# A change to a kernel

A Trainium2 kernel in Tile. Each change is traced through the code before it is run; then its result is given, and at the end why.

## The inputs

From the reference program:

~~~python
D_MODEL = 2048
BATCH = 1
SEQ = 512
DEPTH = 1
N_MIXERS = 2
GRID_W = 64
N_HEADS = 16
HEAD_DIM = D_MODEL // N_HEADS
WIN_H_MAX = 8
WIN_W = 16
CONV_WIDTH = 31
D_FF = 4 * D_MODEL
N_CONV_LAYERS = (DEPTH + N_MIXERS - 1) // N_MIXERS
N_NA_LAYERS = DEPTH // N_MIXERS
NORM_EPS = 1e-5
kernel_name = "hybrid_conformer_natten_encoder"
_drawn_inputs = setup_inputs
def setup_inputs(seed: int = 0) -> dict:
    key = jax.random.key(seed)
    ks = jax.random.split(key, 24)
    def nrm(k, shape, scale):
        return jax.random.normal(k, shape, jnp.float32) * scale
    d = D_MODEL
    return {
        "x": nrm(ks[0], (BATCH, SEQ, d), 1.0),
        "norm_mix_g": 1.0 + nrm(ks[1], (DEPTH, d), 0.02),
        "norm_ffn_g": 1.0 + nrm(ks[2], (DEPTH, d), 0.02),
        "final_norm_g": 1.0 + nrm(ks[3], (d,), 0.02),
        "conv_w_pw1": nrm(ks[4], (N_CONV_LAYERS, d, 2 * d), d ** -0.5),
        "conv_b_pw1": nrm(ks[5], (N_CONV_LAYERS, 2 * d), 0.02),
        "conv_w_dw": nrm(ks[6], (N_CONV_LAYERS, CONV_WIDTH, d), CONV_WIDTH ** -0.5),
        "conv_b_dw": nrm(ks[7], (N_CONV_LAYERS, d), 0.02),
        "conv_ln_g": 1.0 + nrm(ks[8], (N_CONV_LAYERS, d), 0.02),
        "conv_ln_b": nrm(ks[9], (N_CONV_LAYERS, d), 0.02),
        "conv_w_pw2": nrm(ks[10], (N_CONV_LAYERS, d, d), d ** -0.5),
        "conv_b_pw2": nrm(ks[11], (N_CONV_LAYERS, d), 0.02),
        "na_w_qkv": nrm(ks[12], (N_NA_LAYERS, d, 3 * d), d ** -0.5),
        "na_b_qkv": nrm(ks[13], (N_NA_LAYERS, 3 * d), 0.02),
        "na_rpb": nrm(ks[14], (N_NA_LAYERS, N_HEADS, 2 * WIN_H_MAX - 1, 2 * WIN_W - 1), 0.1),
        "na_w_o": nrm(ks[15], (N_NA_LAYERS, d, d), d ** -0.5),
        "na_b_o": nrm(ks[16], (N_NA_LAYERS, d), 0.02),
        "ffn_w_up": nrm(ks[17], (DEPTH, d, D_FF), d ** -0.5),
        "ffn_w_down": nrm(ks[18], (DEPTH, D_FF, d), D_FF ** -0.5),
    }
def setup_inputs(seed=0):
    import zlib
    import numpy as np
    out = dict(_drawn_inputs(seed))
    spreads = {}
    factors = {'norm_mix_g': 4.394,
     'norm_ffn_g': 3.32,
     'final_norm_g': 8.683,
     'conv_b_pw1': 4.394,
     'conv_ln_g': 4.199,
     'conv_ln_b': 4.88,
     'conv_b_pw2': 3.203,
     'conv_b_dw': 7.13}
    for name, (base, spread) in spreads.items():
        noise = np.random.default_rng([zlib.crc32(name.encode()), seed]).standard_normal(out[name].shape)
        drawn = base * np.exp(spread * noise) if base else spread * noise
        out[name] = __import__('jax').numpy.asarray(drawn.astype(out[name].dtype))
    for name, factor in factors.items():
        out[name] = (out[name] * factor).astype(out[name].dtype)
    return out
~~~

## The kernel

This version passes the check below. Lines that stand in the diff are not repeated here, as marked.

~~~python
from contextlib import ExitStack
import concourse.bass as bass
import concourse.tile as tile
from concourse import mybir
from concourse.masks import make_identity
from concourse._compat import with_exitstack
F32 = mybir.dt.float32
F32R = mybir.dt.float32r
AF = mybir.ActivationFunctionType
ALU = mybir.AluOpType
PSUM = bass.MemoryType.PSUM
P = 128
T = 512
D = 2048
DFF = 8192
NK = D // P
CW = 31
HALF = CW // 2
UW = T + CW - 1
EPS = 1e-5
C_GMIX, C_GFFN, C_GFIN, C_BA, C_BG, C_BDW, C_LNG, C_LNB, C_BPW2 = (16 * i for i in range(9))
# ... lines 22 to 37 stand in the diff
def conformer_layer(ctx: ExitStack, tc: tile.TileContext, xT, vecs, wdw, w1, w2, wup, wdn, outT):
    nc = tc.nc
    const = ctx.enter_context(tc.tile_pool(name="const", bufs=1))
    acts = ctx.enter_context(tc.tile_pool(name="acts", bufs=1))
    wpool = ctx.enter_context(tc.tile_pool(name="wpool", bufs=4))
    pp = ctx.enter_context(tc.tile_pool(name="pp", bufs=1, space=PSUM))
    ctx.enter_context(tc.manual_schedule(engines={mybir.EngineType.PE}))
    vec = const.tile([P, 144], F32, name="vec")
    wd = const.tile([P, NK, CW], F32, name="wd")
    ones = const.tile([P, P], F32, name="ones")
    nc.vector.memset(ones, 1.0)
    ident = const.tile([P, P], F32, name="ident")
# ... lines 50 to 55 stand in the diff
    nc.vector.memset(mhalf, -0.5)
    def col(base, k):
        return vec[:, base + k : base + k + 1]
    pieces = []
    w1v = w1.rearrange("(k p) (s c) -> p s k c", p=P, s=2)
    for j in range(NK):
        for k in range(0, NK, 4):
            pieces.append((w1v[:, :, k : k + 4, j * P : (j + 1) * P], [P, 2, 4, P]))
    n_p1 = len(pieces)
    def wide(w, r0, c0):
        pieces.append((w[r0 : r0 + 2 * P, c0 : c0 + 512].rearrange("(k p) c -> p k c", p=P), [P, 2, 512]))
    for g in range(4):
        for k in range(0, NK, 2):
            wide(w2, k * P, g * 512)
    for c in range(DFF // FF_CHUNK):
        for g in range(FF_CHUNK // 512):
            for k in range(0, NK, 2):
                wide(wup, k * P, c * FF_CHUNK + g * 512)
        for g in range(4):
            for k in range(0, FF_CHUNK // P, 2):
                wide(wdn, c * FF_CHUNK + k * P, g * 512)
    raws, prepped = {}, {}
    state = {"raw": 0, "prep": 0}
    def fetch(upto):
        while state["raw"] < min(upto, len(pieces)):
            i = state["raw"]
            src, shape = pieces[i]
            r = wpool.tile(shape, F32, tag="wr", name=f"wr{i}")
            if len(shape) == 4:
                for s in range(2):
                    nc.sync.dma_start(out=r[:, s], in_=src[:, s])
            else:
# ... lines 88 to 109 stand in the diff
        nc.tensor.matmul(out, lhsT=wl, rhs=xh, start=False, stop=stop, **kw)
# ... lines 111 to 148 stand in the diff
    for _ in range(WARM):
        nc.tensor.matmul(warm[:, 0:P], lhsT=ones, rhs=ones, start=True, stop=True)
    xg = [ph1.tile([P, 4, T], F32, tag=f"v{g}", name=f"x{g}", bufs=1) for g in range(4)]
    def load_x(k, n):
        nc.sync.dma_start(
            out=xg[k // 4][:, k % 4 : k % 4 + n, :],
            in_=xT[k * P : (k + n) * P].rearrange("(k p) t -> p k t", p=P),
        )
    nc.scalar.dma_start(out=vec, in_=vecs)
    load_x(0, 1)
    fetch(1)
    load_x(1, 1)
    load_x(2, 2)
    load_x(4, 2)
    fetch(2)
    load_x(6, 2)
    load_x(8, 4)
    fetch(3)
    load_x(12, 4)
    fetch(4)
    nc.sync.dma_start(out=wd, in_=wdw)
    ubuf = [ph1.tile([P, UW], F32, tag=f"u{i}", name=f"u{i}", bufs=1) for i in range(3)]
    for u in ubuf:
        nc.gpsimd.memset(u[:, 0:HALF], 0.0)
        nc.gpsimd.memset(u[:, HALF + T : UW], 0.0)
    def x_of(k):
        return xg[k // 4][:, k % 4, :]
    def split_scaled(pool, tag, name, src, g):
        hi = pool.tile([P, T], F32R, tag=tag[0], name=f"{name}h", bufs=1)
        lo = pool.tile([P, T], F32R, tag=tag[1], name=f"{name}l", bufs=1)
        nc.scalar.activation(out=hi, in_=src, func=AF.Copy, scale=g)
        nc.vector.scalar_tensor_tensor(
            out=lo, in0=src, scalar=g, in1=hi.bitcast(F32), op0=ALU.mult, op1=ALU.subtract
        )
        return hi, lo
    ah, al = [None] * NK, [None] * NK
    ssp = bank("x", "ssx")
    ss = ph1.tile([P, T], F32, tag="S", name="ss", bufs=1)
    for k in range(NK):
        if k % 4 == 2 or k == 0:
            prep(min((k + 2) // 4 + 1, 4))
        ah[k], al[k] = split_scaled(acts, (f"a{2 * k}", f"a{2 * k + 1}"), f"hx{k}", x_of(k), col(C_GMIX, k))
    for k in range(NK):
        sq = ph1.tile([P, T], F32, tag=("sq", "vt", "pc")[k % 3], name=f"sqx{k}")
        eng = SQ_ENG[k]
        if eng == "A":
            nc.scalar.activation(out=sq, in_=x_of(k), func=AF.Square)
        else:
            (nc.gpsimd if eng == "P" else nc.vector).tensor_mul(out=sq, in0=x_of(k), in1=x_of(k))
        if k == 0:
            nc.vector.tensor_copy(out=ssp, in_=sq)
        else:
            nc.vector.tensor_add(out=ss if k == NK - 1 else ssp, in0=sq, in1=ssp)
    def pw1(j, t0=0, n=T, more=False, hooks=None):
        pa, pg = bank("mm", f"pa{j}_{t0}")[:, 0:n], bank("mm", f"pg{j}_{t0}")[:, 0:n]
        for k in range(0, NK, 4):
            i = 4 * j + k // 4
            prep(min(i + 4, n_p1))
            wh, wl = prepped[i] if more else prepped.pop(i)
            for kk in range(4):
                if hooks and k + kk in hooks:
                    hooks[k + kk]()
                xh, xl = ah[k + kk][:, t0 : t0 + n], al[k + kk][:, t0 : t0 + n]
                for s, b in ((0, pa), (1, pg)):
                    mm3(b, wh[:, s, kk], wl[:, s, kk], xh, xl, k + kk == 0, k + kk == NK - 1)
        return pa, pg
    vg = [None] * 4
    box = {}
    def glu(j, pa, pg, t0=0):
        n = pa.shape[1]
        tg = ph1.tile([P, T], F32, tag="tg", name=f"tg{j}_{t0}", bufs=1)[:, 0:n]
        if j < PRE:
            nc.vector.tensor_mul(out=tg, in0=pg, in1=box["rmix"])
            pg = tg
# ... lines 223 to 228 stand in the diff
            pa = ta
        nc.vector.scalar_tensor_tensor(
            out=ubuf[j % 3][:, HALF + t0 : HALF + t0 + n],
            in0=pa,
            scalar=col(C_BA, j),
            in1=tg,
# ... lines 235 to 270 stand in the diff
                scalar=wd[:, j, c : c + 1],
                in1=src,
# ... lines 273 to 289 stand in the diff
            c = CW - 1 - i
            nc.tensor.matmul(
# ... lines 292 to 298 stand in the diff
    def shift():
        box["kb"] = bank("y", "kb")
        nc.tensor.matmul(box["kb"], lhsT=nmean, rhs=vg[0][:, 0, :], start=True, stop=True)
    def sums(j):
        v = vg[j // 4][:, j % 4, :]
        if j < SHIFT_FROM:
            nc.vector.tensor_add(out=v, in0=v, in1=box["kb"])
        sq = ph1.tile([P, T], F32, tag="sq", name=f"sq{j}")
        nc.scalar.activation(out=sq, in_=v, func=AF.Square)
        box[j] = (v, sq)
        if j == NK - 2:
            return
        if j == 0:
            box["S"] = ph1.tile([P, T], F32, tag="S", name="S", bufs=1)
            box["Q"] = ph1.tile([P, T], F32, tag="Q", name="Q", bufs=1)
            nc.gpsimd.tensor_copy(out=box["S"], in_=v)
            nc.gpsimd.tensor_copy(out=box["Q"], in_=sq)
        else:
            nc.gpsimd.tensor_add(out=box["S"], in0=box["S"], in1=v)
# ... lines 318 to 327 stand in the diff
        banks = pw1(j, hooks={X_AT[1]: x_sum, X_AT[2]: x_scale} if j == X_AT[0] else None)
        if j < PRE - 1:
            held = banks
            continue
        if j == PRE - 1:
            xn = ph1.tile([P, 3, T], F32, tag="xn", name="xn", bufs=1)
            for k in range(NK):
                t = xn[:, k % 3, :]
                if k % 2:
                    nc.gpsimd.tensor_mul(out=t, in0=x_of(k), in1=box["rmix"])
                else:
                    nc.vector.tensor_mul(out=t, in0=x_of(k), in1=box["rbank"])
                ah[k], al[k] = split_scaled(acts, (f"a{2 * k}", f"a{2 * k + 1}"), f"hn{k}", t, col(C_GMIX, k))
            if PRE == 2:
                glu(0, *held)
        glu(j, *banks)
        if j == 3:
            shift()
            for i in range(2):
                sums(i)
        if j >= 1:
            conv(j - 1, POOL_TAPS[j - 1])
            if j >= 3:
                sums(j - 1)
        if j == NK - 3:
            box["dgw"] = ph1.tile([P, PE_TAPS, P], F32, tag="xn", name="dgw", bufs=1)
            for i in range(PE_TAPS):
# ... lines 355 to 450 stand in the diff
    def group(nk, rows_hi, rows_lo, hooks=None, split=0):
        n = ng["n"]
        ng["n"] += 1
        banks = box["banks"] = [bank("mm" if n % 2 == 0 else "xxxy"[m], f"g{n}_{m}") for m in range(4)]
        i0 = pi["i"]
        pi["i"] += nk // 2
# ... lines 457 to 463 stand in the diff
            tok = slice(t0, t0 + w)
            order = [(kk, m) for kk in range(2) for m in range(4)]
            if w < T:
                order = [(kk, m) for m in range(4) for kk in range(2)]
            for kk, m in order:
                k = 2 * p + kk
                c = slice(m * P, (m + 1) * P)
                mm3(
                    banks[m][:, tok],
                    wh[:, kk, c],
                    wl[:, kk, c],
                    rows_hi[k][:, tok],
                    rows_lo[k][:, tok],
                    k == 0 and t0 == 0,
                    k == nk - 1,
                    skip_group_check=split > 0,
                )
        return banks
    hT = []
    gh, gl = [], []
    Q2 = None
# ... lines 485 to 491 stand in the diff
            for i in range(4):
                t = ph2.tile([P, 4, T], F32, tag=f"h{i}", name=f"h{i}", bufs=1)
                nc.sync.dma_start(out=t, in_=xT[i * 4 * P : (i + 1) * 4 * P].rearrange("(k p) t -> p k t", p=P))
                hT.append(t)
            Q2 = ph2.tile([P, T], F32, tag="Q2", name="Q2", bufs=1)
        for m in range(4):
            k = 4 * g + m
            h = hT[g][:, m, :]
            nc.vector.scalar_tensor_tensor(
                out=h, in0=banks[m], scalar=col(C_BPW2, k), in1=h, op0=ALU.add, op1=ALU.add
            )
            if g < 3:
                hi, lo = split_scaled(ph2, (f"b{2 * k}", f"b{2 * k + 1}"), f"g{k}", h, col(C_GFFN, k))
            else:
                hi, lo = split_scaled(acts, (f"a{16 + 2 * m}", f"a{17 + 2 * m}"), f"g{k}", h, col(C_GFFN, k))
            gh.append(hi)
            gl.append(lo)
            sq = ph2.tile([P, T], F32, tag="sq", name=f"sqh{k}")
            nc.scalar.activation(out=sq, in_=h, func=AF.Square)
            if k == 0:
                nc.gpsimd.tensor_copy(out=Q2, in_=sq)
            else:
# ... lines 514 to 522 stand in the diff
    Q3 = ph2.tile([P, T], F32, tag="Q2", name="Q3", bufs=1)
    for c in range(n_chunks):
        zh, zl = [], []
        for g in range(kc // 4):
            banks = group(NK, gh, gl, ffn_hooks if c == 0 and g == 0 else None)
            for m in range(4):
                k = 4 * g + m
                t = acts.tile([P, T], F32, tag=f"a{24 + k % 3}", name=f"zt{c}_{k}")
                nc.vector.scalar_tensor_tensor(
                    out=t, in0=banks[m], scalar=0.0, in1=r2, op0=ALU.max, op1=ALU.mult
                )
                z = acts.tile([P, T], F32, tag=f"a{27 + k % 3}", name=f"z{c}_{k}")
                nc.scalar.activation(out=z, in_=t, func=AF.Square)
                hi = acts.tile([P, T], F32R, tag=f"a{2 * k}", name=f"zh{c}_{k}")
                lo = acts.tile([P, T], F32R, tag=f"a{2 * k + 1}", name=f"zl{c}_{k}")
                nc.scalar.copy(out=hi, in_=z)
                nc.vector.tensor_sub(out=lo, in0=z, in1=hi.bitcast(F32))
                zh.append(hi)
                zl.append(lo)
        for g in range(4):
            end = c == n_chunks - 1
            if end and g == 3:
                break
            banks = group(kc, zh, zl)
            for m in range(4):
                k = 4 * g + m
                h = hT[g][:, m, :]
                nc.vector.tensor_add(out=h, in0=h, in1=banks[m])
                if end:
                    sq = ph2.tile([P, T], F32, tag=f"b{k}", name=f"sqo{k}", bufs=1)
                    nc.scalar.activation(out=sq, in_=h, func=AF.Square)
                    nc.scalar.activation(out=h, in_=h, func=AF.Copy, scale=col(C_GFIN, k))
                    if k == 0:
                        nc.vector.tensor_copy(out=Q3, in_=sq)
                    else:
                        nc.vector.tensor_add(out=Q3, in0=Q3, in1=sq)
# ... lines 559 to 594 stand in the diff
    fin_sum(HT)
    fin_scale(HT)
def kernel(**inputs):
    import numpy as np
    import concourse.bacc as bacc
    from concourse.bass_utils import run_bass_kernel_spmd
    a = {k: np.asarray(v) for k, v in inputs.items()}
    def cols(v):
        return v.reshape(-1, P).T
    arrays = {
        "xT": np.ascontiguousarray(a["x"][0].T),
        "vecs": np.ascontiguousarray(
            np.concatenate(
                [
                    cols(a["norm_mix_g"][0]),
                    cols(a["norm_ffn_g"][0]),
                    cols(a["final_norm_g"]),
                    cols(a["conv_b_pw1"][0]),
                    cols(a["conv_b_dw"][0]),
                    cols(a["conv_ln_g"][0]),
                    cols(a["conv_ln_b"][0]),
                    cols(a["conv_b_pw2"][0]),
                ],
                axis=1,
            )
        ),
        "wdw": np.ascontiguousarray(a["conv_w_dw"][0].reshape(CW, NK, P).transpose(2, 1, 0)),
        "w1": np.ascontiguousarray(a["conv_w_pw1"][0]),
        "w2": np.ascontiguousarray(a["conv_w_pw2"][0]),
        "wup": np.ascontiguousarray(a["ffn_w_up"][0]),
        "wdn": np.ascontiguousarray(a["ffn_w_down"][0]),
    }
    nc = bacc.Bacc("TRN2", target_bir_lowering=False, num_devices=1)
    args = [
        nc.dram_tensor(n, v.shape, mybir.dt.from_np(v.dtype), kind="ExternalInput").ap() for n, v in arrays.items()
    ]
    out = nc.dram_tensor("outT", (D, T), F32, kind="ExternalOutput").ap()
    with tile.TileContext(nc, schedule_with_timeline_sim=True) as tc:
        conformer_layer(tc, *args, out)
    r = run_bass_kernel_spmd(nc, [arrays], core_ids=[0])
    return np.ascontiguousarray(r.results[0]["outT"].T)[None]
~~~

## The check

Each version is built for the chip and then run in the instruction-level simulator with its race detector on. The run must end, and the outputs must be finite and agree with the reference within bounds. A version can fail by a data race, a semaphore race, a deadlock, NaN or inf, wrong values, a read of memory that it has not written, or a refusal by the build. The simulator fills memory that was never written with NaN and refuses most reads of bytes that still belong to an earlier tile. Tile gives a tile its slot at its first write; tiles of one tag take their slots in the order in which the code first writes them, while other ready work may be reordered; a deadlock over slots is found when the kernel is built. The race detector takes semaphore waits and drains, with what follows from them, as order. Queue order serves between TensorE's matmuls and transposes, except in the row-tile case below; on another engine it does not order a compute instruction's write after an earlier compute instruction's read, whatever the distance. It also counts as data races, when nothing orders them, two engines on one PSUM bank and 32-partition quadrant, reads included; two matmuls from different row tiles of one tiling mode into one bank and quadrant; and two Pool instructions in which different Q7 cores both read or both write the same 16 partitions, the cores being counted from each operand's start partition. A wait on an engine's compute instruction covers its earlier compute instructions. Most reads of SBUF or PSUM bytes last written under another tensor's name are refused, padding included.

## Change 1, to the kernel above

~~~diff
--- before.py
+++ after.py
@@ -22,16 +22,16 @@
 HT = T // 2
 EDGE = HT + 16
 POOL_TAPS = [5, 6] * 7 + [9]
-LAST_POOL, LAST_PE = (7, 7), (8, 11)
+LAST_POOL, LAST_PE = (7, 7), (6, 8)
 PE_TAPS = max(LAST_PE)
 PRE = 2
 SQ_ENG = "AAPAAPAAPAAPAAPA"
 SHIFT_FROM = 4
 WARM = 12
 X_AT = (1, 2, 4)
-PE_AT = (3, 7, 9)
-LN_FIRST = 3
-LN_AT = ((0, 2), (0, 3), (HT, 0))
+PE_AT = (4, 6)
+TAIL = (3, 3, 2)
+LN_AT = ((0, 3), (HT, 0))
 FF_CHUNK = 1024
 FIN_POOL = (3, 7)
 @with_exitstack
@@ -50,6 +50,9 @@
     make_identity(nc, ident)
     tiny = const.tile([P, 1], F32, name="tiny")
     nc.scalar.activation(out=tiny, in_=ones[:, 0:1], func=AF.Sigmoid)
+    invd = const.tile([P, 2], F32, name="invd")
+    nc.vector.memset(invd[:, 0:1], 1.0 / D)
+    nc.vector.memset(invd[:, 1:2], -1.0 / D)
     nmean = const.tile([P, P], F32, name="nmean")
     nc.vector.memset(nmean, -1.0 / P)
     mhalf = const.tile([P, 4], F32, name="mhalf")
@@ -88,22 +91,33 @@
                 nc.sync.dma_start(out=r, in_=src)
             raws[i] = r
             state["raw"] += 1
+    def split_hi(i):
+        shape = pieces[i][1]
+        r = raws[i]
+        hi = wpool.tile(shape, F32R, tag="wh", name=f"wh{i}")
+        lo = wpool.tile(shape, F32R, tag="wl", name=f"wl{i}")
+        prepped[i] = (hi, lo)
+        nc.scalar.copy(out=hi, in_=r)
+    def split_lo(i, eng):
+        r = raws.pop(i)
+        hi, lo = prepped[i]
+        eng.tensor_tensor(out=lo, in0=r, in1=hi.bitcast(F32), op=ALU.subtract)
     def prep(upto):
         fetch(upto + 2)
         while state["prep"] < min(upto, len(pieces)):
             i = state["prep"]
+            state["prep"] += 1
+            if i:
+                split_hi(i)
+                split_lo(i, nc.gpsimd if 1 < i < n_p1 else nc.vector)
+                continue
             shape = pieces[i][1]
             r = raws.pop(i)
-            hi = wpool.tile(shape, F32R, tag="wh", name=f"wh{i}")
-            lo = wpool.tile(shape, F32R, tag="wl", name=f"wl{i}")
-            eng = nc.gpsimd if 1 < i < n_p1 + 2 else nc.vector
-            for sl in (slice(0, 1), slice(1, 2)) if i == 0 else (slice(0, 2),):
-                nc.scalar.copy(out=hi[:, sl], in_=r[:, sl])
-                ins = eng.tensor_tensor(out=lo[:, sl], in0=r[:, sl], in1=hi[:, sl].bitcast(F32), op=ALU.subtract)
-            if n_p1 <= i < n_p1 + 4:
-                tc.keep_in_program_order(ins)
+            hi, lo = (wpool.tile(shape, F32R, tag=t, name=f"{t}{i}") for t in ("wh", "wl"))
+            for h in range(2):
+                nc.scalar.copy(out=hi[:, h], in_=r[:, h])
+                nc.vector.tensor_tensor(out=lo[:, h], in0=r[:, h], in1=hi[:, h].bitcast(F32), op=ALU.subtract)
             prepped[i] = (hi, lo)
-            state["prep"] += 1
     def mm3(out, wh, wl, xh, xl, start, stop, **kw):
         nc.tensor.matmul(out, lhsT=wh, rhs=xh, start=start, stop=False, **kw)
         nc.tensor.matmul(out, lhsT=wh, rhs=xl, start=False, stop=False, **kw)
@@ -111,38 +125,38 @@
     banks_of = {"mm": 4, "x": 3, "y": 1}
     def bank(tag, name):
         return pp.tile([P, T], F32, tag=tag, name=name, bufs=banks_of[tag])
-    def spread(r, name, pool, out=None, tag="x"):
+    def diag(r, name, pool):
         n = r.shape[1]
-        dg = pool.tile([P, n, P], F32, tag=f"diag{n}", name=f"dg_{name}", bufs=1)
+        dg = pool.tile([P, 4, P], F32, tag="diag", name=f"dg_{name}", bufs=2 if pool is ph1 else 1)[:, 0:n]
         nc.vector.tensor_tensor(
             out=dg,
             in0=ident[:, None, :].to_broadcast([P, n, P]),
             in1=r[:, :, None].to_broadcast([P, n, P]),
             op=ALU.mult,
         )
-        if out is None:
-            out = bank(tag, f"sp_{name}")[:, 0 : n * P]
-        nc.tensor.matmul(out, lhsT=ones, rhs=dg.rearrange("p a b -> p (a b)"), start=True, stop=True)
+        return dg
+    def spread(dg, out, start=True):
+        nc.tensor.matmul(
+            out, lhsT=ones, rhs=dg.rearrange("p a b -> p (a b)"), start=start, stop=True, skip_group_check=True
+        )
         return out
-    def colsum(b, c0, parts, t0, n, first, last):
+    def colsum(b, c0, parts, t0, n, first, last, neg=0):
         for i, part in enumerate(parts):
             for t in range(n):
                 nc.tensor.matmul(
                     b[:, c0 + t : c0 + t + 1],
                     lhsT=part[:, t0 + t * P : t0 + (t + 1) * P],
-                    rhs=ones[:, 0:1],
+                    rhs=invd[:, neg : neg + 1],
                     start=first and i == 0 and t == 0,
                     stop=last and i == len(parts) - 1,
                     skip_group_check=True,
                 )
-    def rms_sum(parts, name, pool, t0=0, n=4, tag="x"):
-        b = bank(tag, f"cs_{name}")
-        colsum(b, 0, parts, t0, n, True, True)
+    def rms_scale(b, name, pool, n=4):
         ms = pool.tile([P, n], F32, tag=f"ms{n}", name=f"ms_{name}", bufs=2)
-        nc.vector.tensor_scalar(out=ms, in0=b[:, 0:n], scalar1=1.0 / D, scalar2=EPS, op0=ALU.mult, op1=ALU.add)
+        nc.vector.tensor_scalar_add(out=ms, in0=b[:, 0:n], scalar1=EPS)
         r = pool.tile([P, n], F32, tag=f"rr{n}", name=f"rr_{name}", bufs=2)
         nc.gpsimd.tensor_tensor(out=r, in0=ms, in1=mhalf[:, 0:n], op=ALU.pow)
-        return r
+        return diag(r, name, pool)
     p1 = ExitStack()
     ph1 = p1.enter_context(tc.tile_pool(name="ph1", bufs=2, reuse_waits="tile"))
     warm = bank("y", "warm")
@@ -223,6 +237,7 @@
         nc.scalar.activation(out=tg, in_=pg, func=AF.Sigmoid, bias=col(C_BG, j))
         if j == NK - 1 and t0:
             nc.scalar.activation(out=tiny, in_=tg[:, 0:1], func=AF.Silu)
+            split_hi(n_p1 + 3)
         if j < PRE:
             ta = ph1.tile([P, T], F32, tag="ta", name=f"ta{j}", bufs=1)
             nc.vector.tensor_mul(out=ta, in0=pa, in1=box["rmix"])
@@ -235,36 +250,34 @@
             op0=ALU.add,
             op1=ALU.mult,
         )
-    def conv(j, npool, t0=0, n=T, npe=0):
+    def conv_parts(j, npool, t0=0, n=T, npe=0):
         u = ubuf[j % 3][:, t0 : t0 + n + CW - 1]
-        pc = None
-        for c in range(npool):
+        vt = ph1.tile([P, T], F32, tag="vt", name=f"vt{j}_{t0}")[:, 0:n]
+        if t0 == 0:
+            box["chain"] = [bank("x", f"acc{j}_{i}") for i in range(2)]
+        chain = [b[:, t0 : t0 + n] for b in box["chain"]]
+        end = CW - npe
+        pc = []
+        def on_pool(c):
             pm = ph1.tile([P, T], F32, tag="pm", name=f"pm{j}_{t0}_{c}", bufs=3)[:, 0:n]
             if c == 0:
                 nc.scalar.activation(
                     out=pm, in_=u[:, 0:n], func=AF.Identity, scale=wd[:, j, 0:1], bias=col(C_BDW, j)
                 )
-            else:
-                nc.scalar.activation(out=pm, in_=u[:, c : c + n], func=AF.Copy, scale=wd[:, j, c : c + 1])
-            if pc is None:
-                pc = pm
-            else:
-                pn = ph1.tile([P, T], F32, tag="pc", name=f"pc{j}_{t0}_{c}")[:, 0:n]
-                nc.gpsimd.tensor_add(out=pn, in0=pc, in1=pm)
-                pc = pn
-        vt = ph1.tile([P, T], F32, tag="vt", name=f"vt{j}_{t0}")[:, 0:n]
-        if t0 == 0:
-            box["chain"] = [bank("x", f"acc{j}_{i}") for i in range(2)]
-        chain = [b[:, t0 : t0 + n] for b in box["chain"]]
-        end = CW - npe
-        for c in range(npool, end):
+                pc.append(pm)
+                return
+            nc.scalar.activation(out=pm, in_=u[:, c : c + n], func=AF.Copy, scale=wd[:, j, c : c + 1])
+            pn = ph1.tile([P, T], F32, tag="pc", name=f"pc{j}_{t0}_{c}")[:, 0:n]
+            nc.gpsimd.tensor_add(out=pn, in0=pc[-1], in1=pm)
+            pc.append(pn)
+        def on_vector(c):
             acc = chain[(c - npool) % 2]
             src = acc
             if c == npool and j >= SHIFT_FROM:
                 src = box["kb"][:, t0 : t0 + n]
             elif c < npool + 2:
                 nc.vector.tensor_scalar_mul(out=acc, in0=u[:, c : c + n], scalar1=wd[:, j, c : c + 1])
-                continue
+                return
             nc.vector.scalar_tensor_tensor(
                 out=acc if c < end - 1 else vt,
                 in0=u[:, c : c + n],
@@ -273,17 +286,19 @@
                 op0=ALU.mult,
                 op1=ALU.add,
             )
-        nc.vector.tensor_add(out=vt, in0=vt, in1=chain[(end - npool) % 2])
-        if j % 4 == 0 and t0 == 0:
+        def join():
+            nc.vector.tensor_add(out=vt, in0=vt, in1=chain[(end - npool) % 2])
+        return on_pool, on_vector, join, vt, pc
+    def conv(j, npool):
+        on_pool, on_vector, join, vt, pc = conv_parts(j, npool)
+        for c in range(npool):
+            on_pool(c)
+        for c in range(npool, CW):
+            on_vector(c)
+        join()
+        if j % 4 == 0:
             vg[j // 4] = ph1.tile([P, 4, T], F32, tag=f"v{j // 4}", name=f"v{j // 4}", bufs=1)
-        v = vg[j // 4][:, j % 4, t0 : t0 + n]
-        if j < NK - 1:
-            nc.gpsimd.tensor_add(out=v, in0=vt, in1=pc)
-            return
-        nc.vector.tensor_add(out=vt, in0=vt, in1=pc)
-        def merge():
-            nc.vector.tensor_add(out=v, in0=vt, in1=acce[:, t0 : t0 + n])
-        return merge
+        nc.gpsimd.tensor_add(out=vg[j // 4][:, j % 4], in0=vt, in1=pc[-1])
     def conv_pe(acce, t0, n, i0, i1, npe):
         u = ubuf[(NK - 1) % 3]
         for i in range(i0, i1):
@@ -292,7 +307,7 @@
                 acce[:, t0 : t0 + n],
                 lhsT=box["dgw"][:, i],
                 rhs=u[:, t0 + c : t0 + c + n],
-                start=i == 0 and t0 == 0,
+                start=i == 0,
                 stop=i == npe - 1,
                 skip_group_check=True,
             )
@@ -318,10 +333,12 @@
             nc.gpsimd.tensor_add(out=box["Q"], in0=box["Q"], in1=sq)
     def x_sum():
         with tc.high_priority():
-            box["rr"] = rms_sum([ss], "mix", ph1)
+            b = bank("x", "cs_mix")
+            colsum(b, 0, [ss], 0, 4, True, True)
+            box["dg"] = rms_scale(b, "mix", ph1)
     def x_scale():
         with tc.high_priority():
-            box["rbank"] = spread(box["rr"], "mix", ph1)
+            box["rbank"] = spread(box["dg"], bank("x", "sp_mix"))
             box["rmix"] = ph1.tile([P, T], F32, name="rmix", bufs=1)
             nc.scalar.copy(out=box["rmix"], in_=box["rbank"])
     for j in range(NK - 1):
@@ -355,96 +372,164 @@
                 c = CW - 1 - i
                 nc.scalar.activation(out=box["dgw"][:, i], in_=ident, func=AF.Copy, scale=wd[:, NK - 1, c : c + 1])
     last = NK - 1
-    halves = (0, HT)
+    halves = (slice(0, HT), slice(HT, T))
     banks_a = pw1(last, 0, EDGE, more=True)
+    fetch(n_p1 + 4)
+    state["prep"] = n_p1 + 4
     glu(last, *banks_a)
     conv(last - 1, POOL_TAPS[last - 1])
     sums(last - 1)
     banks_b = pw1(last, HT, HT)
     S, Q = box["S"], box["Q"]
-    acce = bank("x", "acce")
-    merge = conv(last, LAST_POOL[0], 0, HT, LAST_PE[0])
-    conv_pe(acce, 0, HT, 0, LAST_PE[0], LAST_PE[0])
-    merge()
-    glu(last, *(b[:, EDGE - HT : HT] for b in banks_b), EDGE)
+    ordered = {mybir.EngineType.DVE, mybir.EngineType.Activation, mybir.EngineType.Pool}
+    sqlast = ph1.tile([P, T], F32, tag="sq", name="sqlast")
+    vlast = vg[last // 4][:, last % 4]
+    mus = ph1.tile([P, T], F32, name="mus", bufs=1)
+    sh = [acts.tile([P, T], F32R, tag=f"a{2 * k}", name=f"sh{k}") for k in range(NK)]
+    sl = [acts.tile([P, T], F32R, tag=f"a{2 * k + 1}", name=f"sl{k}") for k in range(NK)]
+    st = [{}, {}]
     def ln_sums(h):
-        colsum(cols, 4 * h, [S, box[last - 1][0]], halves[h], 2, h == 0, False)
-        colsum(cols, 4 * h + 2, [Q, box[last - 1][1]], halves[h], 2, False, False)
-    def ln_stats(h):
-        t0 = halves[h]
-        vlast = vg[last // 4][:, last % 4, :]
-        if h == 0:
-            box["sql"] = ph1.tile([P, T], F32, tag="sq", name="sql")
-        sq = box["sql"]
-        nc.scalar.activation(out=sq[:, t0 : t0 + HT], in_=vlast[:, t0 : t0 + HT], func=AF.Square)
-        colsum(cols, 4 * h, [vlast], t0, 2, False, True)
-        colsum(cols, 4 * h + 2, [sq], t0, 2, False, True)
-        c = cols[:, 4 * h : 4 * h + 4]
-        m2 = ph1.tile([P, 2], F32, name=f"m2{h}", bufs=1)
-        nmu = ph1.tile([P, 2], F32, name=f"nmu{h}", bufs=1)
-        nc.vector.tensor_scalar_mul(out=nmu, in0=c[:, 0:2], scalar1=-1.0 / D)
-        nc.vector.tensor_mul(out=m2, in0=nmu, in1=nmu)
-        var = ph1.tile([P, 2], F32, name=f"var{h}", bufs=1)
-        nc.vector.scalar_tensor_tensor(
-            out=var, in0=c[:, 2:4], scalar=1.0 / D, in1=m2, op0=ALU.mult, op1=ALU.subtract
+        t0 = HT * h
+        colsum(cols, 4 * h, [S, box[last - 1][0]], t0, 2, h == 0, False, 1)
+        colsum(cols, 4 * h + 2, [Q, box[last - 1][1]], t0, 2, False, False)
+    def ln_last(h):
+        t0 = HT * h
+        colsum(cols, 4 * h, [vlast], t0, 2, False, True, 1)
+        colsum(cols, 4 * h + 2, [sqlast], t0, 2, False, True)
+    def ln_square(h):
+        nc.scalar.activation(out=sqlast[:, halves[h]], in_=vlast[:, halves[h]], func=AF.Square)
+    def ln_diag_mean(h):
+        st[h]["dm"] = diag(cols[:, 4 * h : 4 * h + 2], f"mu{h}", ph1)
+    def ln_mean(h):
+        b = cols[:, HT:T]
+        spread(st[h]["dm"], b, h == 1)
+        nc.scalar.copy(out=mus[:, halves[h]], in_=b)
+    def ln_m2(h):
+        st[h]["m2"] = ph1.tile([P, 2], F32, name=f"m2{h}", bufs=1)
+        nc.scalar.activation(out=st[h]["m2"], in_=cols[:, 4 * h : 4 * h + 2], func=AF.Square)
+    def ln_var(h):
+        st[h]["var"] = ph1.tile([P, 2], F32, name=f"var{h}", bufs=1)
+        nc.vector.tensor_sub(out=st[h]["var"], in0=cols[:, 4 * h + 2 : 4 * h + 4], in1=st[h]["m2"])
+    def ln_guard(h):
+        v = st[h]["var"]
+        nc.vector.tensor_scalar(out=v, in0=v, scalar1=0.0, scalar2=EPS, op0=ALU.max, op1=ALU.add)
+    def ln_power(h):
+        st[h]["r"] = ph1.tile([P, 2], F32, name=f"lnr{h}", bufs=1)
+        nc.gpsimd.tensor_tensor(out=st[h]["r"], in0=st[h]["var"], in1=mhalf[:, 0:2], op=ALU.pow)
+    def ln_diag_scale(h):
+        st[h]["dr"] = diag(st[h]["r"], f"lnr{h}", ph1)
+    def ln_scale(h):
+        spread(st[h]["dr"], rstd[:, halves[h]], h == 1)
+    tmp = {}
+    def ln_a(k, h):
+        t = ph1.tile([P, T], F32, tag=("pc", "tg")[k % 2], name=f"lt{k}_{h}", bufs=2 - k % 2)[:, 0:HT]
+        nc.gpsimd.tensor_add(out=t, in0=vg[k // 4][:, k % 4, halves[h]], in1=mus[:, halves[h]])
+        tmp["t", k, h] = t
+    def ln_b(k, h):
+        t = ph1.tile([P, T], F32, tag=("vt", "ta")[k % 2], name=f"lu{k}_{h}", bufs=2 - k % 2)[:, 0:HT]
+        nc.vector.tensor_mul(out=t, in0=tmp["t", k, h], in1=rstd[:, halves[h]])
+        s = ph1.tile([P, T], F32, tag="pm", name=f"ls{k}_{h}", bufs=3)[:, 0:HT]
+        nc.scalar.activation(out=s, in_=t, func=AF.Silu, scale=col(C_LNG, k), bias=col(C_LNB, k))
+        nc.scalar.copy(out=sh[k][:, halves[h]], in_=s)
+        tmp["s", k, h] = s
+    def ln_c(k, h):
+        nc.vector.tensor_sub(
+            out=sl[k][:, halves[h]], in0=tmp["s", k, h], in1=sh[k][:, halves[h]].bitcast(F32)
         )
-        nc.vector.tensor_scalar(out=var, in0=var, scalar1=0.0, scalar2=EPS, op0=ALU.max, op1=ALU.add)
-        lnr = ph1.tile([P, 2], F32, name=f"lnr{h}", bufs=1)
-        nc.gpsimd.tensor_tensor(out=lnr, in0=var, in1=mhalf[:, 0:2], op=ALU.pow)
-        return nmu, lnr
-    def ln_mean(h, nmu):
-        b = rstd[:, HT:T] if h == 0 else cols[:, HT:T]
-        spread(nmu, f"mu{h}", ph1, b)
-        nc.scalar.copy(out=mus[:, halves[h] : halves[h] + HT], in_=b)
-    sh, sl = [None] * NK, [None] * NK
-    mus = ph1.tile([P, T], F32, name="mus", bufs=1)
-    def ln(k, h, on_vector):
-        tok = slice(halves[h], halves[h] + HT)
-        v = vg[k // 4][:, k % 4, tok]
-        t = ph1.tile([P, T], F32, tag="pc", name=f"lt{k}_{h}")[:, 0:HT]
-        (nc.vector if on_vector else nc.gpsimd).tensor_add(out=t, in0=v, in1=mus[:, tok])
-        t2 = ph1.tile([P, T], F32, tag="vt", name=f"lu{k}_{h}")[:, 0:HT]
-        nc.vector.tensor_mul(out=t2, in0=t, in1=rstd[:, tok])
-        s = ph1.tile([P, T], F32, tag="pm", name=f"ls{k}_{h}", bufs=3)[:, 0:HT]
-        nc.scalar.activation(out=s, in_=t2, func=AF.Silu, scale=col(C_LNG, k), bias=col(C_LNB, k))
-        if h == 0:
-            sh[k] = acts.tile([P, T], F32R, tag=f"a{2 * k}", name=f"sh{k}")
-            sl[k] = acts.tile([P, T], F32R, tag=f"a{2 * k + 1}", name=f"sl{k}")
-        nc.scalar.copy(out=sh[k][:, tok], in_=s)
-        nc.vector.tensor_sub(out=sl[k][:, tok], in0=s, in1=sh[k][:, tok].bitcast(F32))
-    npe = LAST_PE[1]
-    merge = conv(last, LAST_POOL[1], HT, HT, npe)
-    rstd = bank("x", "rstd")
-    cols = bank("y", "cols")
-    conv_pe(acce, HT, HT, 0, PE_AT[0], npe)
-    ln_sums(0)
-    ln_sums(1)
-    conv_pe(acce, HT, HT, PE_AT[0], PE_AT[1], npe)
-    with tc.high_priority():
-        nmu, lnr = ln_stats(0)
-    conv_pe(acce, HT, HT, PE_AT[1], PE_AT[2], npe)
-    with tc.high_priority():
-        ln_mean(0, nmu)
-    conv_pe(acce, HT, HT, PE_AT[2], npe, npe)
-    with tc.high_priority():
-        spread(lnr, "lnr0", ph1, rstd[:, 0:HT])
-        for k in range(LN_FIRST):
-            ln(k, 0, k < 2)
-    merge()
-    prep(n_p1 + 4)
-    for k in range(LN_FIRST, 8):
-        ln(k, 0, False)
+    def ln(k, h):
+        ln_a(k, h)
+        ln_b(k, h)
+        ln_c(k, h)
+    with tc.manual_schedule(engines=ordered):
+        acc0, rstd = bank("mm", "acce0"), bank("x", "acce1")
+        npool, npe = LAST_POOL[0], LAST_PE[0]
+        on_pool, on_vector, join, vt, pc = conv_parts(last, npool, 0, HT, npe)
+        split_hi(n_p1)
+        for c in range(npool):
+            on_pool(c)
+            if c in (2, 4):
+                split_hi(n_p1 + c // 2)
+        for c in range(npool, CW - npe):
+            on_vector(c)
+        conv_pe(acc0, 0, HT, 0, npe, npe)
+        glu(last, *(b[:, EDGE - HT : HT] for b in banks_b), EDGE)
+        join()
+        nc.vector.tensor_add(out=vt, in0=vt, in1=pc[-1])
+        nc.vector.tensor_add(out=vlast[:, halves[0]], in0=vt, in1=acc0[:, halves[0]])
+        npool, npe = LAST_POOL[1], LAST_PE[1]
+        on_pool, on_vector, join, vt, pc = conv_parts(last, npool, HT, HT, npe)
+        for c in range(3):
+            on_pool(c)
+        ln_square(0)
+        for c in range(3, npool):
+            on_pool(c)
+        taps = list(range(npool, CW - npe))
+        def some(n):
+            for _ in range(n):
+                if taps:
+                    on_vector(taps.pop(0))
+        some(TAIL[0])
+        cols = bank("y", "cols")
+        ln_sums(0)
+        ln_last(0)
+        conv_pe(rstd, HT, HT, 0, PE_AT[0], npe)
+        split_lo(n_p1, nc.vector)
+        ln_m2(0)
+        ln_diag_mean(0)
+        ln_var(0)
+        some(1)
+        ln_guard(0)
+        ln_power(0)
+        some(TAIL[1])
+        ln_mean(0)
+        conv_pe(rstd, HT, HT, PE_AT[0], PE_AT[1], npe)
+        ln_diag_scale(0)
+        ln_a(0, 0)
+        split_lo(n_p1 + 1, nc.vector)
+        ln_scale(0)
+        ln_sums(1)
+        conv_pe(rstd, HT, HT, PE_AT[1], npe, npe)
+        for k in range(8):
+            if k < 7:
+                ln_a(k + 1, 0)
+            ln_b(k, 0)
+            if k:
+                ln_c(k - 1, 0)
+            some(TAIL[2])
+            if k == 3:
+                split_lo(n_p1 + 2, nc.vector)
+            if k == 5:
+                some(99)
+                join()
+                nc.vector.tensor_add(out=vt, in0=vt, in1=pc[-1])
+                nc.vector.tensor_add(out=vlast[:, halves[1]], in0=vt, in1=rstd[:, halves[1]])
+                ln_square(1)
+        ln_c(7, 0)
+        split_lo(n_p1 + 3, nc.gpsimd)
     def second_sums():
-        box["b"] = ln_stats(1)
-    def second_mean():
-        ln_mean(1, box["b"][0])
+        ln_last(1)
+        with tc.manual_schedule(engines=ordered):
+            ln_m2(1)
+            ln_diag_mean(1)
+            ln_var(1)
+            ln_guard(1)
+            ln_power(1)
+            ln_diag_scale(1)
     def second_scale():
-        spread(box["b"][1], "lnr1", ph1, rstd[:, HT:T])
-        for k in range(8):
-            ln(k, 1, k < 2)
+        ln_mean(1)
+        ln_scale(1)
+        with tc.manual_schedule(engines=ordered):
+            ln_a(0, 1)
+            for k in range(8):
+                if k < 7:
+                    ln_a(k + 1, 1)
+                ln_b(k, 1)
+                if k:
+                    ln_c(k - 1, 1)
+            ln_c(7, 1)
         for k in range(8, NK):
             for h in range(2):
-                ln(k, h, False)
+                ln(k, h)
         p1.close()
     ng = {"n": 0}
     pi = {"i": n_p1}
@@ -457,7 +542,7 @@
         spans = [(h * HT, HT, p) for h in range(2) for p in range(split)]
         spans += [(0, T, p) for p in range(split, nk // 2)]
         for t0, w, p in spans:
-            prep(i0 + p + 3)
+            prep(i0 + p + 3 if t0 or w == T else min(i0 + p + 3, i0 + split))
             if hooks and (t0, p) in hooks:
                 hooks[t0, p]()
             wh, wl = prepped[i0 + p]
@@ -485,7 +570,7 @@
     for g in range(4):
         hooks = {}
         if g == 0:
-            hooks = {LN_AT[0]: second_sums, LN_AT[1]: second_mean, LN_AT[2]: second_scale}
+            hooks = {LN_AT[0]: second_sums, LN_AT[1]: second_scale}
         banks = group(NK, sh, sl, hooks, split=4 if g == 0 else 0)
         if g == 0:
             ph2 = ctx.enter_context(tc.tile_pool(name="ph2", bufs=2, reuse_waits="tile"))
@@ -514,9 +599,11 @@
                 nc.gpsimd.tensor_add(out=Q2, in0=Q2, in1=sq)
     r2 = const.tile([P, T], F32, name="r2")
     def ffn_sum():
-        box["rr"] = rms_sum([Q2], "ffn", ph2)
+        b = bank("x", "cs_ffn")
+        colsum(b, 0, [Q2], 0, 4, True, True)
+        box["dg"] = rms_scale(b, "ffn", ph2)
     def ffn_scale():
-        nc.scalar.copy(out=r2, in_=spread(box["rr"], "ffn", ph2))
+        nc.scalar.copy(out=r2, in_=spread(box["dg"], bank("x", "sp_ffn")))
     ffn_hooks = {(0, 3): ffn_sum, (0, 5): ffn_scale}
     n_chunks = DFF // FF_CHUNK
     kc = FF_CHUNK // P
@@ -559,36 +646,45 @@
     sqs = [ph2.tile([P, T], F32, tag=f"b{12 + m}", name=f"sqo{12 + m}", bufs=1) for m in range(4)]
     def finish(t0):
         tok = slice(t0, t0 + HT)
-        for m in range(4):
-            h = hT[3][:, m, tok]
-            nc.vector.tensor_add(out=h, in0=h, in1=box["banks"][m][:, tok])
-            nc.scalar.activation(out=sqs[m][:, tok], in_=h, func=AF.Square)
-            nc.scalar.activation(out=h, in_=h, func=AF.Copy, scale=col(C_GFIN, 12 + m))
+        with tc.manual_schedule(engines=ordered):
+            for m in range(4):
+                h = hT[3][:, m, tok]
+                nc.vector.tensor_add(out=h, in0=h, in1=box["banks"][m][:, tok])
+                nc.scalar.activation(out=sqs[m][:, tok], in_=h, func=AF.Square)
+                if t0 == 0 and m:
+                    nc.vector.tensor_add(out=Q3[:, tok], in0=Q3[:, tok], in1=sqs[m - 1][:, tok])
             if t0 == 0:
-                nc.vector.tensor_add(out=Q3[:, tok], in0=Q3[:, tok], in1=sqs[m][:, tok])
+                nc.vector.tensor_add(out=Q3[:, tok], in0=Q3[:, tok], in1=sqs[3][:, tok])
+            for m in range(4):
+                h = hT[3][:, m, tok]
+                nc.scalar.activation(out=h, in_=h, func=AF.Copy, scale=col(C_GFIN, 12 + m))
     def fin_sum(t0=0):
-        box["rr"] = rms_sum([Q3] if t0 == 0 else [Q3] + sqs, f"fin{t0}", ph2, t0, 2, "mm")
+        b = bank("mm", f"cs_fin{t0}")
+        colsum(b, 0, [Q3] if t0 == 0 else [Q3] + sqs, t0, 2, True, True)
+        with tc.manual_schedule(engines=ordered):
+            box["dg"] = rms_scale(b, f"fin{t0}", ph2, 2)
     def fin_scale(t0=0):
         tok = slice(t0, t0 + HT)
-        rf = spread(box["rr"], f"fin{t0}", ph2, tag="mm")
+        rf = spread(box["dg"], bank("mm", f"sp_fin{t0}")[:, 0:HT])
         rfs = ph2.tile([P, T], F32, tag="sq", name=f"rfs{t0}")[:, 0:HT]
-        nc.scalar.copy(out=rfs, in_=rf)
-        for gg in range(4):
-            for k2 in range(0, 4, 2):
-                h2 = hT[gg][:, k2 : k2 + 2, tok]
-                if 2 * gg + k2 // 2 in FIN_POOL:
+        with tc.manual_schedule(engines=ordered):
+            nc.scalar.copy(out=rfs, in_=rf)
+            for i in range(8):
+                h2 = hT[i // 2][:, i % 2 * 2 : i % 2 * 2 + 2, tok]
+                if i in FIN_POOL:
                     nc.gpsimd.tensor_mul(out=h2, in0=h2, in1=rfs[:, None, :].to_broadcast([P, 2, HT]))
                 else:
                     nc.vector.tensor_mul(out=h2, in0=h2, in1=rf[:, None, :].to_broadcast([P, 2, HT]))
+        for i in range(8):
             nc.sync.dma_start(
-                out=outT[4 * gg * P : 4 * (gg + 1) * P, tok].rearrange("(k p) t -> p k t", p=P),
-                in_=hT[gg][:, :, tok],
+                out=outT[2 * i * P : 2 * (i + 1) * P, tok].rearrange("(k p) t -> p k t", p=P),
+                in_=hT[i // 2][:, i % 2 * 2 : i % 2 * 2 + 2, tok],
             )
     group(
         kc,
         zh,
         zl,
-        {(HT, 0): lambda: finish(0), (HT, 2): fin_sum, (HT, 3): fin_scale},
+        {(HT, 0): lambda: finish(0), (HT, 1): fin_sum, (HT, 2): fin_scale},
         split=kc // 2,
     )
     finish(HT)
~~~

### Trace

**Step 1. Hunks in order.**
- Constants: `LAST_PE` becomes (6, 8), so `PE_TAPS` is 8; `PE_AT`, `TAIL`, `LN_AT` change.
- `invd` [P,2] holds 1/D and -1/D.
- `prep` splits into `split_hi`/`split_lo` (tags wr, wh, wl).
- `spread` divides into `diag` (tag "diag") and `spread` with a `start` flag; `colsum` multiplies by `invd`; `rms_sum` becomes `rms_scale`.
- `glu` gains `split_hi(n_p1 + 3)`; `conv` is cut into closures by `conv_parts`; `conv_pe` starts at every `i == 0`.
- The tail is rewritten with DVE, Activation and Pool in manual order; `acc0` in "mm", `rstd` in "x", `cols` in "y".
- `group` caps `prep`; `LN_AT` has two hooks; the ffn and final norms use the new helpers; output DMAs go out in eight pieces.

**Step 2. Taps.** Half 0: `npool`=7, `npe`=6, `end`=25. Pool has c=0..6, Vector 7..24, PE 30 down to 25: 31 taps. Half 1: Pool 0..6, Vector 7..22, PE 30 down to 23: 31. Chains: half 0's last index is 17, so chain 1 feeds `vt` and `join` takes chain 18%2=0. Half 1's last index is 15, chain 1, and join takes 0. `some` consumes 3, 1, 3, then 2 each for k=0..3 and the last at k=4: 16. `join` at k=5 thus follows the write of `vt`. `dgw` is [P,8,P], 4096 bytes, within tag "xn".

**Step 3. Does accumulation in `rstd` survive?** `conv_pe(rstd, HT, HT, 0, 4, 8)` has start at i=0: the bank's bits clear, columns 256..511 are set. Taps 4, 5 add. `ln_scale(0)` calls `spread(..., rstd[:, halves[0]], h == 1)`, start False, on columns 0..255, whose bits are clear: it overwrites and clears nothing. Taps 6, 7 still add. This is the one-`first_mm` idiom the Trainium skill's PSUM page gives for groups on disjoint columns. `ln_scale(1)` has start True: bits clear, data at 0..255 stays for `ln(k, 0)` with k ≥ 8, and 256..511 is overwritten after `vlast` was merged. Sound.

**Step 4. `cols`.** `ln_sums(0)` starts at column 0; columns 1..3 have clear bits and overwrite. `ln_last(0)` adds. `ln_mean(0)` overwrites 256..511, start False, bits clear. `ln_sums(1)` writes 4..7 for the first time, bits still clear, and `ln_last(1)` adds. `ln_mean(1)` has start True, which 256..511 needs because those bits are now set; statistics 4..7 keep their data. No stale sum remains.

**Step 5. Arithmetic.** With `neg=1`, columns 0..1 hold -mean; `ln_m2` squares it; columns 2..3 hold E[v²]; `ln_var` subtracts, `ln_guard` clamps and adds EPS. `mus` is -mean and is added. S and Q omit j=14 because `sums` returns at `NK - 2`; `box[last - 1]` supplies it and `vlast`/`sqlast` supply j=15. `rms_scale` adds EPS to a sum already over D. The numbers agree.

**Step 6. Do two engines meet in one bank?** `cols` is read by Activation and Vector and written by TensorE, in one tensor; likewise `rstd`, where Vector reads columns 0..255 while other matmuls target 256..511. Tile's bank tracker serializes same-bank pairs of two engines within a tensor, so the reads of `ln_b` wait for taps 6, 7 emitted before them, and `ln_scale(1)` waits for the reads of `ln_b(7, 0)`.

**Step 7. Bank slots.** "mm": last `pa/pg` pairs fill four; `acc0` needs one from `banks_a`, freed by `glu(last, *banks_a)`. Group 0 takes the rest plus `acc0`'s after the `vlast` add. "x": `acc14` pair, `acc15` pair, `rstd` across three slots; `rstd`'s first write needs `conv(14)`'s join only. "y": `cols` needs `kb` free; kb's final read is tap c=7 of half 1, in `some(3)`, before `ln_sums(0)`. No Vector instruction up to there needs a later TensorE one.

**Step 8. Can tag "pc" (2 slots) lock?** Half 1's `pc[-1]` lives until k=5 on Vector. `lt0` takes the other slot and frees it at `ln_b(0)`; `lt2` is emitted at k=1 after that; `lt4` at k=3 after `ln_b(2)`; `lt6` at k=5 after `ln_b(4)`. A strict rotation would put `lt2` in the held slot and lock, but slots come from a free pool, so one free slot carries the chain. In half 1's `on_pool`, `pc` c=2 waits for half 0's `pc[-1]`, freed by Vector's `vt` add, which needs no later Pool work. This closes on the free-pool rule.

**Step 9. Other tags.** "vt": order vt15_0, lu0, lu2, lu4, vt15_256 (k=4), lu6; each needs only an earlier Silu read. "tg" and "ta", one slot: lt3 follows `ln_b(1)`; lu3 needs Silu 1. "pm", three slots: ls3 needs ls0, released by `ln_c(0)` at k=1. "sq": `sqlast` beside sq14, after sq13's add. "diag": dm0, dr0, then dm1 after `ln_mean(0)`.

**Step 10. Order across engines.** Activation's `ln_square(0)` waits for Vector's half-0 merge; that needs `acc0`, the edge `glu` (Sigmoid issued earlier) and `pc[-1]`, whose seven products are earlier too. `ln_var(0)` needs `ln_m2(0)`, after products 3..6, whose slots free through Pool adds released by the same merge. `ln_diag_scale(0)` needs Pool's power, before `ln_a`. No cycle appears.

**Step 11. Weight pieces.** `fetch(68)` precedes the splits, so raws 64..67 exist; `state["prep"]`=68 keeps `banks_b` from splitting again. wh64..67 wait for wh60..63, freed by `banks_b`. `split_lo` writes 64, 65, 66, 67 once each before group 0 reads. The cap gives min(67..70, 68) in the first half; at (HT, 2), `prep(69)` needs wh64, last used at (HT, 0). Lines 457-463 only index `prepped` and drop nothing from it.

**Step 12. Operands.** `diag` of `cols` gives Vector one PSUM input; `ln_var` likewise; Pool's `ln_a`, `pow` and `split_lo` touch SBUF only. `sh`/`sl` reuse a-tags last read by `banks_b`. In ph1 "diag" is 4096 bytes against 2048 + 1024, with `nmu` gone; ph2, the tighter pool, falls by 1024 while `invd` adds a small padded tile.

**Step 13. Ending.** `finish(0)` adds sqs 0..2 inside the loop and 3 after it; half 1 sums `[Q3] + sqs`. Piece i covers k=2i and 2i+1 on both sides of the DMA. The last group is n=51, odd, on x and y, so the four "mm" banks serve the final norms.

**Step 14. Weighing.** No fault was met. The riskiest new access is the `start=False` write of `rstd[:, 0:HT]` inside an open accumulation, closed by `start=i == 0` in `conv_pe` having cleared the bank. The residual risk is a slot deadlock under manual order, above all "pc", and the unseen behaviour of nested `manual_schedule`. The forecast is a pass.

Verdict before the run: it passes the check (chance of passing: 77 in 100).

### Result

The version passed the check.

## Why change 1 passed

A near version deadlocked:

~~~text
DeadlockException: Deadlock detected!
Tile wh68_4002 (needed by I-4004, InstTensorCopy from kernel.py::100) is waiting for a slot of tag 'wh' of pool 'wpool' (bufs=4); all of that tag's slots are held by wh64_3401, wh65_3414, wh66_3425, wh67_3463.
Tile rstd_3501 (needed by I-3533, InstMatmult from kernel.py::139) is waiting for a slot of tag 'x' of pool 'pp' (bufs=3); all of that tag's slots are held by acc15_0_3399, acc15_1_3400, acce1_3397.
Tile wr70_4000 (needed by I-4001, InstDMACopy from kernel.py::91) is waiting for a slot of tag 'wr' of pool 'wpool' (bufs=4); all of that tag's slots are held by wr66_3192, wr67_3194, wr68_3635, wr69_3661.
[cut]
~~~

From that version to this one:

~~~diff
--- before.py
+++ after.py
@@ -136,6 +136,8 @@
         )
         return dg
-    def spread(dg, out):
-        nc.tensor.matmul(out, lhsT=ones, rhs=dg.rearrange("p a b -> p (a b)"), start=True, stop=True)
+    def spread(dg, out, start=True):
+        nc.tensor.matmul(
+            out, lhsT=ones, rhs=dg.rearrange("p a b -> p (a b)"), start=start, stop=True, skip_group_check=True
+        )
         return out
     def colsum(b, c0, parts, t0, n, first, last, neg=0):
@@ -306,5 +308,5 @@
                 lhsT=box["dgw"][:, i],
                 rhs=u[:, t0 + c : t0 + c + n],
-                start=i == 0 and t0 == 0,
+                start=i == 0,
                 stop=i == npe - 1,
                 skip_group_check=True,
@@ -400,6 +402,6 @@
         st[h]["dm"] = diag(cols[:, 4 * h : 4 * h + 2], f"mu{h}", ph1)
     def ln_mean(h):
-        b = rstd[:, HT:T] if h == 0 else cols[:, HT:T]
-        spread(st[h]["dm"], b)
+        b = cols[:, HT:T]
+        spread(st[h]["dm"], b, h == 1)
         nc.scalar.copy(out=mus[:, halves[h]], in_=b)
     def ln_m2(h):
@@ -418,5 +420,5 @@
         st[h]["dr"] = diag(st[h]["r"], f"lnr{h}", ph1)
     def ln_scale(h):
-        spread(st[h]["dr"], rstd[:, halves[h]])
+        spread(st[h]["dr"], rstd[:, halves[h]], h == 1)
     tmp = {}
     def ln_a(k, h):
@@ -440,5 +442,5 @@
         ln_c(k, h)
     with tc.manual_schedule(engines=ordered):
-        acc0, acc1 = bank("mm", "acce0"), bank("x", "acce1")
+        acc0, rstd = bank("mm", "acce0"), bank("x", "acce1")
         npool, npe = LAST_POOL[0], LAST_PE[0]
         on_pool, on_vector, join, vt, pc = conv_parts(last, npool, 0, HT, npe)
@@ -468,8 +470,8 @@
                     on_vector(taps.pop(0))
         some(TAIL[0])
-        rstd, cols = bank("x", "rstd"), bank("y", "cols")
+        cols = bank("y", "cols")
         ln_sums(0)
         ln_last(0)
-        conv_pe(acc1, HT, HT, 0, PE_AT[0], npe)
+        conv_pe(rstd, HT, HT, 0, PE_AT[0], npe)
         split_lo(n_p1, nc.vector)
         ln_m2(0)
@@ -481,5 +483,5 @@
         some(TAIL[1])
         ln_mean(0)
-        conv_pe(acc1, HT, HT, PE_AT[0], PE_AT[1], npe)
+        conv_pe(rstd, HT, HT, PE_AT[0], PE_AT[1], npe)
         ln_diag_scale(0)
         ln_a(0, 0)
@@ -487,5 +489,5 @@
         ln_scale(0)
         ln_sums(1)
-        conv_pe(acc1, HT, HT, PE_AT[1], npe, npe)
+        conv_pe(rstd, HT, HT, PE_AT[1], npe, npe)
         for k in range(8):
             if k < 7:
@@ -501,5 +503,5 @@
                 join()
                 nc.vector.tensor_add(out=vt, in0=vt, in1=pc[-1])
-                nc.vector.tensor_add(out=vlast[:, halves[1]], in0=vt, in1=acc1[:, halves[1]])
+                nc.vector.tensor_add(out=vlast[:, halves[1]], in0=vt, in1=rstd[:, halves[1]])
                 ln_square(1)
         ln_c(7, 0)
~~~

The easiest place to break was the count of "x" banks. That tag has three, and while half 1 of channel block 15 is open, `acc15_0`, `acc15_1` and `acce1` hold all of them.

The near version asked for a fourth with `rstd, cols = bank("x", "rstd"), bank("y", "cols")`. Its message names exactly these holders. The blocked I-3533 is a matmul in `spread`, that of `ln_mean(0)`, the first writer of `rstd`. TensorE runs in manual order, so the remaining `conv_pe` taps stand behind it. The `vlast` merge that frees `acce1` needs those taps. On Vector, `ln_b(0, 0)` reads `rstd` and precedes the last tap at k=4, which frees `acc15_1`, and the k=5 `join()`, which frees `acc15_0`. `wh68` and `wr70` are downstream.

`acc0, rstd = bank("mm", "acce0"), bank("x", "acce1")` removes the fourth bank. Sharing is sound by the Trainium skill's PSUM rule: one `first_mm` per bank, disjoint columns. `start=i == 0` clears the bits, `ln_scale(0)` with `h == 1` False overwrites columns 0 to 255, and taps 4 to 7 still add in 256 to 511. `ln_mean(0)` moves to `cols[:, HT:T]`, since taps fill the upper half of `rstd`.

The near version's `start=i == 0 and t0 == 0` was also never true for `acc1`; the deadlock hid that (not run).

On a chip. No chip run of this version is shown, and a pass in the simulator leaves that open.

The trace in hindsight. Two reasons are false, without effect on the verdict. Step 11 says that `state["prep"]`=68 keeps `banks_b` from splitting again, but `pw1` caps its `prep` at `n_p1`, which `banks_a` had already reached; the value keeps group 0 from splitting pieces 64 to 67 again. Step 9 says that each "vt" tile needs only an earlier Silu read, but `vt15_0` and `lu0` take slots that earlier adds free. Step 7 decided it: it counts the two chain pairs and `rstd` in three "x" slots and finds that the first write waits only for conv(14)'s join. Steps 3 and 4 close the price of sharing, the `start` flags, with the right columns. Step 2's recount holds: 7+18+6 and 7+16+8 are both 31, and `some` gives 3+1+3+8+1 = 16. Step 8's slot order holds too. Step 14 left nested `manual_schedule` open; the pass settles that for this build, as well as the "pc" doubt. Step 12's "the tighter pool" is a guess that nothing rests on.

To carry over. When engines run in manual order, count the live tiles of each PSUM tag at each first write, and ask whether the release of a held bank stands behind the blocked instruction. If two results then share a bank and quadrant, check that no other matmul there has `start` between the open group's first matmul and its last.
